# A change to a kernel

A Trainium2 kernel in raw Bass. Each change is traced through the code before it is run; then its result is given, and at the end why.

## The inputs

From the reference program:

~~~python
D_MODEL = 2048
BATCH = 1
SEQ = 512
DEPTH = 1
HEAD_DIM = 64
RWKV_WIDTH = 3 * D_MODEL // 8
POOL_WIDTH = D_MODEL // 4
SB_WIDTH = D_MODEL - RWKV_WIDTH - POOL_WIDTH
D_MIX = RWKV_WIDTH + POOL_WIDTH + SB_WIDTH
RWKV_HEADS = RWKV_WIDTH // HEAD_DIM
SB_HEADS = SB_WIDTH // HEAD_DIM
DECAY_RANK = 64
ICLR_RANK = 64
POOL_WINDOWS = (2, 4, 8, 16)
POOL_GROUPS = len(POOL_WINDOWS)
POOL_GROUP_WIDTH = POOL_WIDTH // POOL_GROUPS
SB_BLOCK = 128
RMS_EPS = 1e-6
GN_EPS = 64e-5
A_COLS = 4 * RWKV_WIDTH + DECAY_RANK + ICLR_RANK
B_COLS = 2 * POOL_WIDTH
C_COLS = 4 * SB_WIDTH
IN_COLS = A_COLS + B_COLS + C_COLS
_first_inputs = first_inputs
_narrow_inputs = first_inputs
DEPTH_2 = 2
CHUNK = 64
N_LEFT_CHUNKS = 8
BAND = (N_LEFT_CHUNKS + 1) * CHUNK
A_HEADS = 16
A_HEAD_DIM = 64
A_WIDTH = A_HEADS * A_HEAD_DIM
MAX_REL = 128
N_REL = 2 * MAX_REL + 1
S5_WIDTH = D_MODEL // 2
S5_GROUP = 16
S5_GROUPS = S5_WIDTH // S5_GROUP
S5_STATE = 64
DT_MIN = 0.001
DT_MAX = 0.1
EPS = 1e-6
def setup_inputs(seed=0):
    out = dict(first_inputs(seed))
    for name, value in second_inputs(seed + 1).items():
        if name != "x":
            out[name + "_2"] = value
    return out
def setup_inputs(seed=0):
    import zlib
    import numpy as np
    out = dict(_drawn_inputs(seed))
    spreads = {}
    factors = {'k_k': 7.946,
     'norm_even_g_2': 8.0,
     'w_in_even_2': 8.0,
     'rel_bias_2': 8.0,
     's5_lambda_re_2': 64.0,
     's5_lambda_im_2': 64.0,
     's5_log_dt_2': 64.0,
     's5_b_re_2': 64.0,
     's5_b_im_2': 64.0,
     's5_c_re_2': 64.0,
     's5_c_im_2': 64.0,
     's5_d_2': 8.0,
     'w_glu_2': 8.0,
     'b_glu_2': 30.462,
     'w_out_even_2': 8.0,
     'norm_odd_g_2': 8.0,
     'w_in_odd_2': 8.0,
     'b_forget_2': 8.0,
     'w_out_odd_2': 8.0}
    for name, (base, spread) in spreads.items():
        noise = np.random.default_rng([zlib.crc32(name.encode()), seed]).standard_normal(out[name].shape)
        drawn = base * np.exp(spread * noise) if base else spread * noise
        out[name] = __import__('jax').numpy.asarray(drawn.astype(out[name].dtype))
    for name, factor in factors.items():
        out[name] = (out[name] * factor).astype(out[name].dtype)
    return out
~~~

## The kernel

This version passes the check below. Parts that the changes do not touch are left out, as marked.

~~~python
from contextlib import ExitStack
import numpy as np
import concourse.bass as bass
from concourse import mybir
F32 = mybir.dt.float32
F32R = mybir.dt.float32r
I32 = mybir.dt.int32
ACT = mybir.ActivationFunctionType
ALU = mybir.AluOpType
AX = mybir.AxisListType
P = 128
T = 512
# ... lines 13 to 16 left out
RW_PAIRS, POOL_GROUPS, SB_PAIRS, EV_PAIRS, ODD_HEADS = 6, 4, 6, 8, 16
N_WDAD = 0
N_RWKV = 1
N_POOL = N_RWKV + 4 * RW_PAIRS
N_SB = N_POOL + 2 * POOL_GROUPS
# ... lines 22 to 39 left out
PRM_QN = PRM_POOL + POOL_GROUPS
# ... lines 41 to 118 left out
def build_program(nc, stream, x, params, consts, rel_bias, lora, pool_w, s5_b, s5_c, out):
    with ExitStack() as ctx:
# ... lines 121 to 147 left out
        evac_act = sem("evac_act")
# ... lines 149 to 183 left out
        def arrive(eng):
            eng.drain().then_inc(met, 1)
        def meet(eng, k):
            arrive(eng)
            eng.wait_ge(met, 3 * k)
# ... lines 189 to 209 left out
        def gemm(pe, n, par, free=None, act_ready=None, halves=(0, 1), outputs=1):
            for h in halves:
                if h == 0 or outputs == 2:
                    if free is not None:
                        pe.wait_ge(free[0], free[1] + (h if outputs == 2 else 0))
                bank = h if outputs == 2 else par
                slot = 2 * par + h
                pe.wait_ge(split_done, n * 2 + h + 1)
                for j in range(HK):
                    kt = j if outputs == 2 else HK * h + j
                    if act_ready is not None and (outputs == 1 or h == 0):
                        place = kt if len(act_ready) == 2 else act_ready[2].index(kt)
                        pe.wait_ge(act_ready[0], act_ready[1] + place + 1)
                    dst = ps[:, bank, :]
                    first = kt == 0
                    last = kt == (HK - 1 if outputs == 2 else KT - 1)
                    pe.matmul(dst, w_hi[:, slot, j, :], act_hi[:, kt, :], start=first, stop=False)
                    pe.matmul(dst, w_lo[:, slot, j, :], act_hi[:, kt, :], start=False, stop=False)
                    mm = pe.matmul(dst, w_hi[:, slot, j, :], act_lo[:, kt, :], start=False,
                                   stop=last)
                mm.then_inc(pe_half, 1)
# ... lines 231 to 266 left out
        def first_tensor(pe, n, norm):
# ... lines 268 to 292 left out
            arrive(pe)
            gemm(pe, n + 2, n % 2, free=(evac_dve, KT * norm), act_ready=(norm_lo, KT * norm, NORM_ORDER))
# ... lines 295 to 322 left out
        def out_tensor(pe, layer, n0, before):
            pe.wait_ge(evac_act, before)
            gemm_two(pe, n0, mix_lo, KT * layer, k0=EARLY[layer])
            with pe.Fori(1, KT // 2) as two:
                ft = two * 2
                for j in range(2):
                    gemm(pe, ft + (n0 + j), (n0 + j) % 2, free=(evac_dve, ft + (KT * layer + j - 1)))
# ... lines 330 to 361 left out
            def tile(ft, j, more=True):
                if more:
                    cast(act, ft * 2 + 2 * (n0 + j + 2), (2 * (n0 + j)) % 4)
                act.wait_ge(evac_dve, ft + (KT * layer + j + 1))
                square(act, layer + 1, ft + j, j)
                if not last_layer:
                    res_store(act, ft + j).then_inc(res_stored, 16)
                if more:
                    cast(act, ft * 2 + (2 * (n0 + j + 2) + 1), (2 * (n0 + j) + 1) % 4)
                if not last_layer and isinstance(ft, int) and ft + j < PLAIN:
                    plain_round(act, layer + 1, ft + j)
# ... lines 373 to 461 left out
        def evacuated(act, n, body):
            act.wait_ge(pe_half, n * 2 + 2)
            body().then_inc(evac_act, 1)
        def taken(act, n, par, body):
            cast(act, n * 2 + 4, (2 * par) % 4)
            act.wait_ge(pe_half, n * 2 + 2)
            body().then_inc(evac_act, 1)
            cast(act, n * 2 + 5, (2 * par + 1) % 4)
        x_in = mix[:, :].rearrange("p (b d) -> p b d", b=TB)
        x_n = slots(arena, 0, 16).rearrange("p (b d) -> p b d", b=TB)
        x_t = [slots(arena, 10 + ft) for ft in range(KT)]
        x_st = sb("x_st", [P, 3, TB])
        def gain(norm, ft):
            return prm[:, PRM_G + KT * norm + ft:PRM_G + KT * norm + ft + 1]
        def load_tensor(pe):
            pe.wait_ge(consts_loaded, 64)
            def turn(ft, src):
                for b in range(TB):
                    mm = pe.transpose(ps[:, 2 + ft % 4, b * P:(b + 1) * P], src[:, b, ft * P:(ft + 1) * P], ident[:])
                mm.then_inc(x_turned, 1)
            def scaled(ft):
                if ft % 4 == 0:
                    pe.wait_ge(x_scaled, 4 * (TB - 1) + ft // 4 + 1)
                if ft >= 4:
                    pe.wait_ge(norm_lo, ft - 3)
                turn(ft, x_n)
            for ft in range(4):
                scaled(ft)
            gemm_two(pe, N_WDAD, norm_lo, 0, between=lambda kt: scaled(kt + 4) if kt + 4 < KT else None)
            behind = Filler(pe, [(N_RWKV + 1, (N_RWKV + 1) % 2), (N_RWKV + 2, N_RWKV % 2)])
            for ft in range(KT):
                if ft >= 4:
                    pe.wait_ge(x_back, ft - 3)
                turn(ft, x_in)
                behind.steps(2)
        def load_vector(dve):
            for b in range(TB):
                dve.wait_ge(x_root, b + 1)
                nc.vector.reciprocal(x_st[:, 2, b:b + 1], x_st[:, 1, b:b + 1]).then_inc(x_rstd, 1)
                dve.wait_ge(x_rstd, b + 1)
                for c in range(4):
                    cols = slice(c * T, (c + 1) * T)
                    nc.vector.tensor_scalar(x_n[:, b, cols], x_in[:, b, cols], x_st[:, 2, b:b + 1], None,
                                            ALU.mult).then_inc(x_scaled, 1)
            for ft in range(KT):
                dve.wait_ge(norm_hi, ft + 1)
                nc.vector.scalar_tensor_tensor(
                    out=act_lo[:, ft, :], in0=ps[:, 2 + ft % 4, :], scalar=gain(0, ft),
                    in1=act_hi[:, ft, :].bitcast(F32), op0=ALU.mult, op1=ALU.subtract).then_inc(norm_lo, 1)
            for ft in range(KT):
                dve.wait_ge(x_turned, KT + ft + 1)
                nc.vector.tensor_copy(x_t[ft], ps[:, 2 + ft % 4, :]).then_inc(x_back, 1)
        def load_scalar(act):
            for b in range(TB):
                act.dma_start(x_in[:, b, :], x[b * P:(b + 1) * P, :]).then_inc(x_loaded[b], 16)
            act.wait_ge(eps_set, 1)
            cast(act, 0, 0)
            for b in range(TB):
                act.wait_ge(x_loaded[b], 16)
                nc.scalar.activation(slots(arena, 16, 4), x_in[:, b, :], ACT.Square,
                                     accum_out=x_st[:, 0, b:b + 1]).then_inc(x_sq, 1)
                act.wait_ge(x_sq, b + 1)
                nc.scalar.activation(x_st[:, 1, b:b + 1], x_st[:, 0, b:b + 1], ACT.Sqrt, bias=eps[:, 1:2],
                                     scale=1.0 / D).then_inc(x_root, 1)
            for m in (2, 1, 3):
                cast(act, m, m)
            act.wait_ge(consts_loaded, 64)
            for ft in range(KT):
                act.wait_ge(x_turned, ft + 1)
                nc.scalar.activation(act_hi[:, ft, :], ps[:, 2 + ft % 4, :], ACT.Copy,
                                     scale=gain(0, ft)).then_inc(norm_hi, 1)
        def load_store(act, q0):
            for q in range(q0, q0 + 2):
                act.wait_ge(x_back, 4 * q + 4)
                act.dma_start(residual[4 * q:4 * q + 4, :, :].rearrange("a p t -> p a t"),
                              slots(arena, 10 + 4 * q, 4).rearrange("p (a t) -> p a t", a=4)).then_inc(res_stored, 16)
        pl_raw, pl_gate = ([slots(arena, j) for j in two] for two in ((1, 13), (2, 14)))
        pl_w = slots(arena, 0).rearrange("p (g d) -> p g d", g=POOL_GROUPS)
        pl_inv = slots(arena, 3)[:, 0:POOL_GROUPS * 16].rearrange("p (g t) -> p g t", g=POOL_GROUPS)
        pl_sum = [slots(arena, 4), slots(arena, 5)]
# ... lines 542 to 557 stand in the diff
                n = N_POOL + 2 * g
                act.wait_ge(pl_d, g - 1)
                taken(act, n, n % 2, lambda: nc.scalar.activation(pl_raw[g % 2], ps[:, n % 2, :], ACT.Copy))
                act.wait_ge(pl_mix, g - 1)
                n += 1
                taken(act, n, n % 2, lambda: nc.scalar.activation(pl_gate[g % 2], ps[:, n % 2, :], ACT.Silu))
            act.wait_ge(bias_ready, 18)
            act.dma_start(bias_rows, slots(arena, 27)[0:16, 0:384]).then_inc(bias_stored, 16)
            act.wait_ge(bias_stored, 16)
            casts_ahead(act, N_SB)
        def pool_vector(dve):
            rows, rel = slots(arena, 27)[0:16, 0:384], slots(arena, 28)[0:16, 0:257]
            dve.wait_ge(bias_ready, 16)
            nc.vector.memset(rows, 0.0).then_inc(bias_ready, 1)
            dve.wait_ge(bias_ready, 17)
            nc.vector.tensor_scalar(rows[:, 127:383], rel[:, 256:0:-1], rel[:, 256:257], None,
                                    ALU.subtract).then_inc(bias_ready, 1)
            order = Order(dve, pl_dve)
            dve.wait_ge(pl_const, 32)
            for g in range(POOL_GROUPS):
                window = 2 << g
                n = N_POOL + 2 * g
                dve.wait_ge(evac_act, n + 1)
                cur, shift, k = pl_raw[g % 2], 1, 0
                while shift < window:
                    nxt = pl_sum[k % 2]
                    order.done(nc.vector.tensor_copy(nxt[:, 0:shift], cur[:, 0:shift]))
                    order.then(nc.vector.tensor_tensor(nxt[:, shift:T], cur[:, shift:T],
                                                       cur[:, 0:T - shift], ALU.add))
                    cur, shift, k = nxt, 2 * shift, k + 1
                if g >= 1:
                    dve.wait_ge(pl_y, g)
                mean = pl_sum[k % 2]
                order.done(nc.vector.tensor_tensor(mean[:, 0:16], cur[:, 0:16], pl_inv[:, g, :], ALU.mult))
                order.then(nc.vector.tensor_scalar(mean[:, 16:T], cur[:, 16:T], 1.0 / window, None, ALU.mult))
                nc.vector.tensor_tensor(pl_in, mean, pl_raw[g % 2], ALU.subtract).then_inc(pl_d, 1)
                dve.wait_ge(pl_d, g + 1)
                dve.wait_ge(pl_y, g + 1)
                dve.wait_ge(evac_act, n + 2)
                nc.vector.scalar_tensor_tensor(
                    out=mix_tile(6 + g), in0=ps[:, 2, :], scalar=prm[:, PRM_POOL + g:PRM_POOL + g + 1],
                    in1=pl_gate[g % 2], op0=ALU.mult, op1=ALU.mult).then_inc(pl_mix, 1)
        sq_q, sq_k = slots(arena, 7), slots(arena, 8)
        sb_q, sb_k, sb_v, sb_gate = (slots(arena, i) for i in range(4))
        sb_qn, sb_kn, sb_vt = (slots(arena, i) for i in range(4, 7))
        sb_rt = [slots(arena, 9), slots(arena, 10)]
        ZW = 1280
        sb_m, sb_l_, sb_spt = ([slots(arena, i, 5)[:, h * ZW:(h + 1) * ZW] for h in range(2)] for i in (11, 16, 21))
        sb_wt = sb_l_
        sb_hi, sb_lo = ([slots(arena_r, i, 5)[:, h * ZW:(h + 1) * ZW] for h in range(2)] for i in (11, 16))
        sb_c = slots(arena, 26)
        c_valid, c_neg, c_ntri, c_nones = (sb_c[:, i * P:(i + 1) * P] for i in range(4))
        sb_tri = slots(arena_r, 27)[:, 0:2 * P]
        r_ntri, r_nones = sb_tri[:, 0:P], sb_tri[:, P:2 * P]
        sb_tri_set = sem("sb_tri_set")
        ZOFF = (0, 512, 1024, 896)
        zb = psf[:, 2 * T:2 * T + ZW]
        sb_z = [psf[:, (2 + 3 * h) * T:(2 + 3 * h) * T + ZW] for h in range(2)]
        sb_pe = Steps(sem("sb_pe"), "sumq sumk turn z0 z1 tri0 tri1 pv")
        sb_act = Steps(sem("sb_act"), "rootq rootk vn e0 l0 e1 h0 l1 h1 w0 w1 sqq sqk")
        sb_dve = Steps(sem("sb_dve"), "recq qn reck kn m0 n0 m1 n1 a0 va0 vb0 lo0 a1 va1 vb1 lo1 na0 nb0 na1 nb1 mix")
        def diag(view, which):
            if which == 0:
                return view[:, 0:1152].rearrange("p (a b) -> p a b", b=128)[:, 0:9:4, :]
            return view[:, 896:1024].rearrange("p (a b) -> p a b", a=1)
        class Filler:
            def __init__(self, pe, tiles, shift=0):
                self.pe, self.tiles, self.done, self.shift = pe, tiles, 0, shift
            def steps(self, count):
                for step in range(self.done, min(self.done + count, KT * len(self.tiles))):
                    (n, par), kt = self.tiles[step // KT], step % KT
                    h, j = kt // HK, kt % HK
                    if kt == 0:
                        self.pe.wait_ge(evac_act, n - (1 + self.shift))
                    if j == 0:
                        self.pe.wait_ge(split_done, n * 2 + (h + 1))
                    dst, slot = ps[:, par, :], 2 * par + h
                    self.pe.matmul(dst, w_hi[:, slot, j, :], act_hi[:, kt, :], start=kt == 0, stop=False)
                    self.pe.matmul(dst, w_lo[:, slot, j, :], act_hi[:, kt, :], start=False, stop=False)
                    mm = self.pe.matmul(dst, w_hi[:, slot, j, :], act_lo[:, kt, :], start=False, stop=kt == KT - 1)
# ... lines 638 to 642 left out
        def sb_tensor(pe):
            A, V, S = sb_act, sb_dve, sb_pe
            def unit(u, more):
# ... lines 646 to 657 left out
                pe.wait_ge(evac_act, n + 3)
# ... lines 659 to 672 left out
                if not more:
                    pe.wait_ge(evac_act, N_OUT1)
# ... lines 675 to 705 left out
        def sb_scalar(act):
# ... lines 707 to 718 left out
            def square(u, j):
                act.wait_ge(evac_act, u * 4 + (N_SB + j + 1))
# ... lines 721 to 772 left out
        def sb_vector(dve):
# ... lines 774 to 778 left out
            def unit(u):
# ... lines 780 to 807 left out
                dve.wait_ge(evac_act, u * 4 + (N_SB + 4))
# ... lines 809 to 878 left out
        def rwkv_tensor(pe):
            A, V, S = rw_act, rw_dve, rw_pe
            def unit(u, more):
# ... lines 882 to 884 left out
                def fill(count):
# ... lines 886 to 888 left out
                    for step in steps:
                        j, kt = step // KT, step % KT
                        tile, par = n + (4 + j), (N_RWKV + j) % 2
                        if kt == 0:
                            pe.wait_ge(evac_act, n + (3 + j))
# ... lines 894 to 1080 left out
            gemm(pe, N_RWKV + 3, (N_RWKV + 3) % 2, free=(evac_act, N_RWKV + 2))
# ... lines 1082 to 1087 left out
        def rwkv_scalar(act):
# ... lines 1089 to 1097 left out
            def unit(u, more):
# ... lines 1099 to 1103 left out
                def evac(j):
# ... lines 1105 to 1107 left out
                    nc.scalar.activation(dst, ps[:, par, :], fn).then_inc(evac_act, 1)
# ... lines 1109 to 1169 left out
                else:
                    act.dma_start(pl_w, pool_w.rearrange("g c d -> c g d")).then_inc(pl_const, 16)
                    act.dma_start(slots(arena, 3)[:, 0:POOL_GROUPS * 16],
                                  consts[:, C_INV:C_INV + POOL_GROUPS * 16]).then_inc(pl_const, 16)
# ... lines 1174 to 1206 left out
        def rwkv_vector(dve):
# ... lines 1208 to 1214 left out
            dve.wait_ge(evac_act, 1)
# ... lines 1216 to 1221 left out
            def shift(u, j):
# ... lines 1223 to 1228 left out
                dve.wait_ge(evac_act, u * 4 + (j + 2))
# ... lines 1230 to 1370 left out
        def attention_tensor(pe, at):
            A, V, S = at.act, at.dve, at.pe
            width = P // at.heads
            def unit(u, more):
                n = u * 4 + at.n0
                S.start(u)
                def fill(j):
                    if more:
                        gemm(pe, n + (4 + j), (at.n0 + j) % 2, free=(evac_act, n + (3 + j - at.shift)))
                def early(k0, k1):
                    if not more:
                        if k0 == 0:
                            pe.wait_ge(evac_act, N_OUT3 - at.shift)
                        gemm_two(pe, N_OUT3, mix_lo, KT * at.layer, k0=k0, k1=k1)
                A.wait_before(pe, u)
                pe.wait_ge(evac_act, n + (3 - at.shift))
# ... lines 1387 to 1422 left out
            for j in range(at.heads + 1, 4):
                gemm(pe, at.n0 + j, (at.n0 + j) % 2, free=(evac_act, at.n0 + j - 1 - at.shift))
# ... lines 1425 to 1488 left out
        def attention_vector(dve, at):
            A, V, S = at.act, at.dve, at.pe
            tt, ts = nc.vector.tensor_tensor, nc.vector.tensor_scalar
            def unit(u):
# ... lines 1493 to 1497 left out
                dve.wait_ge(evac_act, u * 4 + (at.n0 + 1 - at.shift))
                V.mark(nc.vector.tensor_copy(at_q, at_q_in), "qc")
                dve.wait_ge(evac_act, u * 4 + (at.n0 + 2 - at.shift))
# ... lines 1501 to 1521 left out
                dve.wait_ge(evac_act, u * 4 + (at.n0 + 4 - at.shift))
# ... lines 1523 to 1547 left out
        def even_tensor(pe):
            A, V, S = ev_act, ev_dve, ev_pe
            def unit(u, j, more):
                n = u * 2 + N_EVEN
                S.start(u)
                def half(tile, h):
                    if more:
                        gemm(pe, n + 2 + tile, (N_EVEN + tile) % 2, free=(evac_act, n + (tile + 1 - EV_LAST)),
# ... lines 1556 to 1579 left out
                if not more:
                    pe.wait_ge(evac_act, GLU_TAKEN)
                    gemm(pe, N_GLU, N_GLU % 2, outputs=2, act_ready=(glu_lo, 0))
# ... lines 1583 to 1595 left out
            def turn(u):
                pe.wait_ge(evac_act, u * 2 + (N_EVEN + 1 - EV_LAST))
# ... lines 1598 to 1665 left out
        def even_vector(dve):
            A, V, S = ev_act, ev_dve, ev_pe
            tt, ts = nc.vector.tensor_tensor, nc.vector.tensor_scalar
            def unit(u):
# ... lines 1670 to 1697 left out
                dve.wait_ge(evac_act, u * 2 + (N_EVEN + 2 - EV_LAST))
# ... lines 1699 to 1731 left out
        def forget_scalar(act):
            act.dma_start(at_cmask, consts[:, C_ODD:C_ODD + P]).then_inc(at_const, 16)
            act.wait_ge(first_summed, 3)
            nc.scalar.activation(fg_t[0], first_out[0][0:FR, :], ACT.Identity,
                                 bias=prm[0:FR, PRM_BF:PRM_BF + 1]).then_inc(evac_act, 1)
            act.wait_ge(first_summed, 4)
            nc.scalar.activation(at_q_in, first_out[1], ACT.Copy, scale=odd.scale).then_inc(evac_act, 1)
# ... lines 1739 to 1746 left out
        def forget_vector(dve):
            dve.wait_ge(at_const, 16)
            dve.wait_ge(evac_act, N_F + 1 - odd.shift)
# ... lines 1750 to 1807 left out
        def s5_tensor(pe):
# ... lines 1809 to 1859 left out
            def tile(i, par, more=True):
                S.start(i)
                n = i * 3 + N_ZB
                bank = (N_ZB + par) % 2
                fill = Filler(pe, [(n + j, (bank + j) % 2) for j in range(3)], 16)
                states_in(i, not (isinstance(i, int) and i == 0))
                fill.steps(27)
                direct(i, not (isinstance(i, int) and i == 0))
                states_out(i, par)
                fill.steps(10)
                if more:
                    form(i + 1, 1 - par)
                fill.rest()
                S.finish()
            for n in range(N_U + 3, N_U + S5_TILES):
                gemm(pe, n, n % 2, free=(evac_act, n - 17))
# ... lines 1876 to 1881 left out
            for n in (N_EVEN, N_EVEN + 1):
                gemm(pe, n, n % 2, free=(evac_act, n - 17))
        def s5_scalar(act):
# ... lines 1885 to 1890 left out
            def take_u(j):
                n = N_U + j
                if j < 2:
                    act.wait_ge(first_summed, j + 1)
                    nc.scalar.activation(mix_tile(8 + j), first_out[j], ACT.Copy).then_inc(evac_act, 1)
# ... lines 1896 to 1929 left out
            def spill(i, j, par):
# ... lines 1931 to 1942 left out
                act.wait_ge(evac_act, n - 15)
                act.dma_start(to.rearrange("a p t -> (a p) t"), place).then_inc(kept, 16)
            def tile(i, later, par, more=True):
                if later:
                    spill(i - 1, 2, 1 - par)
                spill(i, 0, par)
                if more:
                    tables(i + 1, 1 - par)
                if later:
                    act.wait_ge(s5_out, i)
                    gelu(i - 1)
                spill(i, 1, 1 - par)
                if more:
                    copy_in(i + 1, True)
                    matrices(i + 1)
# ... lines 1958 to 2178 left out
            def tile(i, par, more=True):
                rotate(i, par, not (isinstance(i, int) and i == 0))
                if more:
                    make(i + 1, 1 - par)
                output(i)
# ... lines 2184 to 2196 left out
        def glu_tensor(pe):
            for j in range(1, 4):
                n = N_GLU + j
                gemm(pe, n, n % 2, free=(evac_act, GLU_TAKEN + 2 * j - 1), outputs=2)
        def glu_scalar(act):
            act.dma_start(slots(arena, 0, 8).rearrange("p (j t) -> p j t", j=8),
                          gates.rearrange("j p t -> p j t")).then_inc(gate_loaded, 16)
            for o in range(8):
                n, h = N_GLU + o // 2, o % 2
                if h == 0:
                    cast(act, n * 2 + 4, (2 * n) % 4)
                act.wait_ge(pe_half, n * 2 + h + 1)
                if o >= 2:
                    act.wait_ge(glu_mul, o - 1)
                nc.scalar.activation(glu_sg[h], ps[:, h, :], ACT.Sigmoid,
                                     bias=prm[:, PRM_BGLU + o:PRM_BGLU + o + 1]).then_inc(evac_act, 1)
                if h == 1:
                    cast(act, n * 2 + 5, (2 * n + 1) % 4)
        def glu_vector(dve):
            dve.wait_ge(gate_loaded, 16)
            for o in range(8):
                dve.wait_ge(evac_act, GLU_TAKEN + o + 1)
                nc.vector.tensor_tensor(glu_sg[o % 2], glu_sg[o % 2], mix_tile(8 + o),
                                        ALU.mult).then_inc(glu_sgm, 1)
                dve.wait_ge(glu_sgm, o + 1)
                nc.vector.tensor_tensor(mix_tile(8 + o), glu_sg[o % 2], glu_gate[o],
                                        ALU.mult).then_inc(glu_mul, 1)
        glu_sgm = sem("glu_sgm")
        out_nat = slots(arena, 0, 16).rearrange("p (b d) -> p b d", b=TB)
        def result_tensor(pe):
            for ft in range(KT):
                pe.wait_ge(norm_t, 2 * KT + ft + 1)
                if ft >= 2:
                    pe.wait_ge(out_copied, ft - 1)
                for b in range(TB):
                    mm = pe.transpose(ps[:, 2 + ft % 2, b * P:(b + 1) * P],
                                      norm_in[ft % 4][:, b * P:(b + 1) * P], ident[:])
                mm.then_inc(out_turned, 1)
        def result_scalar(act):
            for ft in range(KT):
                act.wait_ge(out_turned, ft + 1)
                nc.scalar.activation(out_nat[:, :, ft * P:(ft + 1) * P], blocks(ps[:, 2 + ft % 2, :]),
                                     ACT.Copy).then_inc(out_copied, 1)
                if ft % 4 == 3:
                    cols = slice((ft - 3) * P, (ft + 1) * P)
                    act.wait_ge(out_copied, ft + 1)
                    act.dma_start(out[:, cols].rearrange("(b p) d -> p b d", p=P),
                                  out_nat[:, :, cols]).then_inc(out_stored, 16)
            act.wait_ge(out_stored, 16 * 4)
        @block.gpsimd
        def _(pool):
            for c, v in enumerate((64 * RMS_EPS, RMS_EPS, GN_EPS, 1.0, np.pi / 2)):
                last = nc.gpsimd.memset(eps[:, c:c + 1], float(v))
            last.then_inc(eps_set, 1)
            def rest(m, s, turn=None):
                pool.wait_ge(cast_done, m + 1 if turn is None else turn + 1)
                src = first_raw if isinstance(m, int) and m in (2, 3) else raw
                nc.gpsimd.tensor_tensor(w_lo[:, s, :, :], src[:, s % 2, :, :],
                                        w_hi[:, s, :, :].bitcast(F32), ALU.subtract).then_inc(split_done, 1)
            def rests(m0, m1):
                for m in range(m0, min(m1, -(-m0 // 4) * 4)):
                    rest(m, m % 4)
                with pool.Fori(-(-m0 // 4), m1 // 4) as i:
                    for s in range(4):
                        rest(i * 4 + s, s)
                for m in range(m1 // 4 * 4, m1):
                    rest(m, m % 4)
            for turn, m in enumerate((0, 2, 1, 3)):
                rest(m, m, turn)
            rests(4, 2 * (N_OUT1 + 2))
            mix_rest(pool, 0)
            rests(2 * (N_OUT1 + 2), 2 * (N_U + 2))
            s5_gpsimd(pool, rests)
            rests(2 * (N_EVEN + 2), 2 * (N_F + 2))
            rests(2 * (N_F + 2), 2 * (N_OUT3 + 2))
            mix_rest(pool, 2)
            rests(2 * (N_OUT3 + 2), 2 * N_TILES)
        @block.tensor
        def _(pe):
            load_tensor(pe)
# ... lines 2277 to 2283 stand in the diff
            s5_first_tensor(pe)
            pe.wait_ge(met, 3 * 4)
            s5_tensor(pe)
            meet(pe, 5)
            even_tensor(pe)
            meet(pe, 6)
            glu_tensor(pe)
            meet(pe, 7)
            out_tensor(pe, 1, N_OUT2, GLU_TAKEN + 8)
            forget_tensor(pe)
            pe.wait_ge(met, 3 * 8)
            attention_tensor(pe, odd)
            meet(pe, 9)
            out_tensor(pe, 2, N_OUT3, N_OUT3 - odd.shift)
            meet(pe, 10)
            result_tensor(pe)
        @block.scalar
        def _(act):
            load_scalar(act)
            taken(act, N_WDAD, 0, lambda: nc.scalar.activation(slots(arena, 29), ps[:, 0, :], ACT.Copy))
            rwkv_scalar(act)
            arrive(act)
            pool_scalar(act)
            meet(act, 2)
            sb_scalar(act)
            meet(act, 3)
            mix_round(act, (KT - 1,))
            out_scalar(act, 0, N_OUT1)
            norm_scalar(act, 1)
            meet(act, 4)
            s5_scalar(act)
            meet(act, 5)
            bias_scalar(act)
            even_scalar(act)
            meet(act, 6)
            glu_scalar(act)
            meet(act, 7)
            mix_split_scalar(act, 1)
            out_scalar(act, 1, N_OUT2)
            norm_scalar(act, 2)
            meet(act, 8)
            forget_scalar(act)
            attention_scalar(act, odd)
            meet(act, 9)
            mix_round(act, (KT - 1,))
            out_scalar(act, 2, N_OUT3)
            norm_scalar(act, 3)
            meet(act, 10)
            result_scalar(act)
        @block.vector
        def _(dve):
            dve.wait_ge(consts_loaded, 64)
            load_vector(dve)
            rwkv_vector(dve)
            arrive(dve)
            pool_vector(dve)
            meet(dve, 2)
            sb_vector(dve)
            meet(dve, 3)
            out_vector(dve, 0, N_OUT1)
            norm_vector(dve, 1)
            meet(dve, 4)
            s5_vector(dve)
            meet(dve, 5)
            bias_vector(dve)
            even_vector(dve)
            meet(dve, 6)
            glu_vector(dve)
            meet(dve, 7)
            mix_split_vector(dve, 1)
            out_vector(dve, 1, N_OUT2)
            norm_vector(dve, 2)
            meet(dve, 8)
            forget_vector(dve)
            attention_vector(dve, odd)
            meet(dve, 9)
            out_vector(dve, 2, N_OUT3)
            meet(dve, 10)
            norm_vector(dve, 3)
def weight_tile(w, cols):
# ... lines 2364 to 2366 left out
def weight_stream(i):
# ... lines 2368 to 2370 left out
    tiles += [weight_tile(w1, 3200 + T * j + P * g) for g in range(POOL_GROUPS) for j in range(2)]
# ... lines 2372 to 2421 left out
~~~

## The check

Each version is built for the chip and then run in the instruction-level simulator with its race detector on. The run must end, and the outputs must be finite and agree with the reference within bounds. A version can fail by a data race, a semaphore race, a deadlock, NaN or inf, wrong values, a read of memory that it has not written, or a refusal by the build. The simulator fills memory that was never written with NaN and refuses most reads of bytes that still belong to an earlier tile.

## Change 1, to the kernel above

~~~diff
--- before.py
+++ after.py
@@ -542,16 +542,21 @@
         pl_in = slots(arena, 6)
         pl_out = slots(arena, 7)
         def pool_tensor(pe):
+            def tile(i):
+                n = N_POOL + i
+                gemm(pe, n, n % 2, free=(evac_act, n - 1))
             for g in range(POOL_GROUPS):
-                if g < POOL_GROUPS - 1:
-                    for n in range(N_POOL + 2 * g + 4, N_POOL + 2 * g + 6):
-                        gemm(pe, n, n % 2, free=(evac_act, n - 1))
+                tile(g + 4)
+                if g == POOL_GROUPS - 1:
+                    tile(g + 5)
                 if g == 0:
                     pe.wait_ge(pl_const, 32)
                 pe.wait_ge(pl_d, g + 1)
                 if g >= 1:
                     pe.wait_ge(pl_mix, g)
                 pe.matmul(ps[:, 2, :], pl_w[:, g, :], pl_in, start=True, stop=True).then_inc(pl_y, 1)
+            arrive(pe)
+            tile(POOL_GROUPS + 5)
         def pool_scalar(act):
             act.dma_start(slots(arena, 28)[0:16, 0:257], rel_bias).then_inc(bias_ready, 16)
             for g in range(2, POOL_GROUPS):
@@ -2277,7 +2282,6 @@
             rwkv_tensor(pe)
             arrive(pe)
             pool_tensor(pe)
-            meet(pe, 2)
             sb_tensor(pe)
             meet(pe, 3)
             out_tensor(pe, 0, N_OUT1, N_OUT1)
~~~

### Trace

1. Hunk 1, `pool_tensor`: GEMM tiles are redistributed over g. The old loop issues two per g for g=0..2; the new one issues `tile(g + 4)` each g, `tile(g + 5)` at g=3, and `tile(POOL_GROUPS + 5)` after an `arrive(pe)` now placed inside the function. Touched: banks 0/1, weight slots, `evac_act`, `split_done`, `pe_half`, `met`. Hunk 2: `meet(pe, 2)` goes, so PE loses both its second arrival there and the wait `met >= 6`.

2. Are the same tiles issued in the same order? N_RWKV=1, N_POOL=1+24=25, N_SB=25+8=33. Old: g=0 gives 29,30; g=1 31,32; g=2 33,34. New: g=0 gives 29; g=1 30; g=2 31; g=3 `tile(7)`=32 and `tile(8)`=33; after the loop `tile(9)`=34. The set is 29..34, ascending, parity n%2 unchanged, so `pe_half` counts keep their meaning.

3. Does the later issue starve someone? First trip: gemm 29 needs evac_act>=28. PE then waits pl_const 32 and pl_d>=1. DVE g=0 needs evac_act>=26 for raw, gives pl_d=1, then waits pl_y 1 and evac_act>=27. Scalar takes 29 after pl_d>=1 and pe_half>=60, both available; evac_act becomes 30. It then wants pl_mix>=1, which follows PE's matmul g=0. Nothing here needs tile 30 early.

4. Middle trips. g=1: gemm 30 needs evac_act>=29; PE then waits pl_d>=2 (DVE: evac_act>=28, pl_y>=1) and pl_mix>=1. Scalar takes 30, evac_act=31, and casts 64 and 65 for tile 32. DVE g=2 needs evac_act>=30 and pl_y>=2, then PE runs with pl_mix>=2. These all have earlier producers.

5. Last trip, g=3. gemm 32 needs evac_act>=31: met. gemm 33 needs evac_act>=32, from scalar taking 31, which needs only pl_d>=2 and pe_half>=64; its weights 66, 67 are cast in that same `taken`. DVE g=3 waits evac_act>=32 and pl_y>=3; PE gets pl_d=4, and pl_mix>=3 follows pl_y 3 and evac_act>=31. The matmul goes out. DVE's final product needs evac_act>=33, scalar taking 32, which needs pl_mix>=2 and pe_half 66. No circle.

6. Tile 34 waits evac_act>=33 and halves 68, 69, cast by `taken` of 32. Its bank 0 held tile 32, evacuated at count 33. Could scalar block in `casts_ahead(act, N_SB)` on tile 34? Its body is unseen, but PE reaches 34 with no wait on `met`, so such a wait would be served.

7. Bank 2 across groups: matmul g waits `pl_mix >= g`, so DVE's read of g-1 is over. For g=0 PE now arrives after gemm 29 rather than 30, needing evac_act 28 instead of 29. pl_d>=1 still follows DVE's `arrive(dve)`, with its drain after rwkv. Scalar's last rwkv reads lie in omitted lines; nothing printed shows one of bank 2 left open.

8. Does arriving before tile 34 expose anything? The arrival uses `eng.drain()` after the matmul on `pl_w` and `pl_in`, so slots 0 and 6 may be reused by the others past met>=6. Tile 34 reads only w_hi/w_lo and act_hi/act_lo and writes bank 0. Its evacuation as sb tile 34 is covered by `pe_half`. No arena slot is read after the arrival, so the reuse is safe.

9. What replaces PE's lost wait? The danger is sb work writing banks 2..7 while DVE still reads `ps[:, 2, :]` for g=3. The visible wait in the sb unit is `pe.wait_ge(evac_act, n + 3)`, 36 at u=0. Counts stop at 33 in the pool phase; 34 comes only from sb_scalar, after scalar's `meet(act, 2)`, which holds DVE's drained arrival. So anything behind evac_act>=34 is ordered after the bank 2 read. A prologue gemm of tile 35 with the usual n-1 free would wait exactly 34. Lines 646 to 657 and 675 to 705 are left out, so their first waits are not confirmed.

10. Can `met` be met by the wrong increment? PE's arrivals: after rwkv, in pool, and at meet 3. The third comes after sb units, which require sb_dve and sb_act marks, made only once both engines passed met>=6. So the six are the intended ones, and 9 likewise. PE's total stays two before meet 3.

11. Weighing: tile order, counts and arrivals hold. The riskiest new access is PE's first sb write to bank 2 against DVE's last pool read, closed by `pe.wait_ge(evac_act, n + 3)` through scalar's meet, barring an unseen earlier write. The forecast is a pass.

Verdict before the run: it passes the check (chance of passing: 87 in 100).

### Result

The version passed the check. It also gave the right result on a Trainium2 chip.

## Why change 1 passed

A near version deadlocked:

~~~text
DeadlockException: Deadlock detected!
simulate(): machine quiescent with 7 timeline(s) still parked — deadlock:
  Core 0: ACT waits for PE, PE waits for ACT.
  The program has branches, so an instruction said to be still to come may never run.
  Core 0: ACT is stuck at I-11144 (Activation, kernel.py:458): pe_half (Sem106) is 66 and must be >= 67. PE I-5322 (Matmult, kernel.py:636) would add 1, but comes 26 instructions after I-5295, where PE is stuck; 141 more instructions would add to it.
[cut]
~~~

From that version to this one:

~~~diff
--- before.py
+++ after.py
@@ -543,7 +543,11 @@
         pl_out = slots(arena, 7)
         def pool_tensor(pe):
+            def tile(i):
+                n = N_POOL + i
+                gemm(pe, n, n % 2, free=(evac_act, n - 1))
             for g in range(POOL_GROUPS):
-                n = N_POOL + g + 4
-                gemm(pe, n, n % 2, free=(evac_act, n - 1))
+                tile(g + 4)
+                if g == POOL_GROUPS - 1:
+                    tile(g + 5)
                 if g == 0:
                     pe.wait_ge(pl_const, 32)
@@ -552,4 +556,6 @@
                     pe.wait_ge(pl_mix, g)
                 pe.matmul(ps[:, 2, :], pl_w[:, g, :], pl_in, start=True, stop=True).then_inc(pl_y, 1)
+            arrive(pe)
+            tile(POOL_GROUPS + 5)
         def pool_scalar(act):
             act.dma_start(slots(arena, 28)[0:16, 0:257], rel_bias).then_inc(bias_ready, 16)
@@ -2277,5 +2283,4 @@
             arrive(pe)
             pool_tensor(pe)
-            arrive(pe)
             sb_tensor(pe)
             meet(pe, 3)
~~~

The easiest place to break was the supply of tiles 33 and 34 before `sb_tensor`. The near version issued only `n = N_POOL + g + 4` for g=0..3, that is tiles 29 to 32, then arrived and entered `sb_tensor`. Its message shows `pe_half` at 66, exactly two halves for each of tiles 0 to 32. ACT needed 67, the first half of tile 33. The PE increment that could add it was I-5322, 26 instructions after I-5295, where PE was stuck; the message says PE waited for ACT.

The wait that held ACT is not printed. It is likely a cast waiting for its weight slot, since the last printed pool call is `casts_ahead(act, N_SB)`.

This version adds `tile(g + 5)` at g=3 and `tile(POOL_GROUPS + 5)` after the loop. Those are tiles 33 and 34, bringing `pe_half` to 70 before PE enters `sb_tensor`. Both can run: tile 33 needs `evac_act` 32 and halves 66, 67, cast while taking 31; tile 34 needs 33 and halves 68, 69, cast while taking 32. Neither waits on `met`.

The rule comes from the code and the message: a semaphore producer must not stand behind a wait that its own consumer can meet only after that producer's increment. Moving `arrive(pe)` ahead of tile 34 keeps one arrival in this place.

The trace in hindsight. Steps 2 and 6 decided it: the set 29..34 is complete, and PE "reaches 34 with no wait on `met`", so ACT's need for tile 33 or 34 is served. Step 11 ranked bank 2 as the riskiest access instead; the near run points to the tile supply. Step 5 is false in saying that taking 31 "needs only pl_d>=2 and pe_half>=64": ACT's order also puts it behind taking 30, which needs `pl_mix` 1. That is harmless, as PE has already waited for `pl_mix` 2 at g=2. Steps 6, 7 and 9 rested on left-out lines. The pass settles their doubts for the simulator: no deadlock, and no reported race on bank 2. On the chip only the right result is known.

To carry over. When GEMM tiles move between PE phases, recount the completion semaphore at the phase boundary and check that every tile the other engine's casts or evacuations need before that engine can meet PE's next wait on it is issued before that wait.
